# Two conditioned layers: convolution, grouped-query attention and gated feed-forward blocks

A Trainium2 kernel in Tile, and a series of changes to it. Each change is traced through the code, then its result is given.

The kernel runs a convolution layer and an attention layer over 256 context and 1024 latent tokens, each followed by a feed-forward block, with activations stored feature by token. Float32 operands are split into a rounded F32R part and a remainder, and `mm3` accumulates three matmul products per 128-row block in one PSUM bank. Background generators in `bgq` are advanced by `pump`, so that attention units, projections and normalisation are coded in alternation; `attn_stream` codes the scores of one unit beside the `values` of the unit before. Large SBUF tiles share one-slot tags such as `T4`, `T5` and `T6`, while PSUM is one tile of eight banks handed out by `set_banks` and `bank`, or for the scores by offsets in `sring`. Semaphores and slot waits are generated from the order in which the code accesses each tile and bank.

## The inputs

The reference program's inputs, by name, type and shape:

~~~text
x: float32 [1, 1024, 1024]
c: float32 [1, 1024]
ctx: float32 [1, 256, 1024]
c_ctx: float32 [1024]
w_mod: float32 [2, 1024, 6144]
b_mod: float32 [2, 6144]
norm_g: float32 [2, 4, 1024]
conv_w_pw1: float32 [1, 1024, 2048]
conv_b_pw1: float32 [1, 2048]
conv_w_dw: float32 [1, 31, 1024]
conv_b_dw: float32 [1, 1024]
conv_ln_g: float32 [1, 1024]
conv_ln_b: float32 [1, 1024]
conv_w_pw2: float32 [1, 1024, 1024]
conv_b_pw2: float32 [1, 1024]
attn_wq: float32 [1, 1024, 1024]
attn_wk: float32 [1, 1024, 256]
attn_wv: float32 [1, 1024, 256]
attn_wo: float32 [1, 1024, 1024]
attn_q_g: float32 [1, 64]
attn_k_g: float32 [1, 64]
ffn_w1: float32 [2, 1024, 2816]
ffn_w3: float32 [2, 1024, 2816]
ffn_w2: float32 [2, 2816, 1024]
~~~

## The kernel

This version passes the check below. Parts that the changes do not touch are left out, as marked.

~~~python
from contextlib import ExitStack, contextmanager
import numpy as np
import concourse.bass as bass
import concourse.tile as tile
from concourse import mybir
F32 = mybir.dt.float32
F32R = mybir.dt.float32r
I32 = mybir.dt.int32
AF = mybir.ActivationFunctionType
ALU = mybir.AluOpType
AX = mybir.AxisListType
P = 128
D = 1024
KT = D // P
CTX = 256
SEQ = 1024
TOK = CTX + SEQ
DFF = 2816
FT = DFF // P
GRP = 4
NH, NKV, HD = 16, 4, 64
CW = 31
PAD = CW // 2
NJ = TOK // P
EPS = 1e-6
MAGIC = float(0x5F3759DF)
CONST = (("cT", (KT, 2)), ("ident", (P,)), ("ones", (1,)), ("blk", (4,)), ("bmod", (2, 48)), ("ng", (2, 4, KT)),
         ("bpw1", (2 * KT,)), ("bcs", (KT * 8,)), ("selp", (8,)), ("chan", (16,)), ("lng", (KT,)), ("lnb", (KT,)), ("bpw2", (KT,)),
         ("qg", (2,)), ("kg", (2,)))
SIZES = (4, 4, 4, 4, 3, 3)
GROUPS = [list(range(sum(SIZES[:i]), sum(SIZES[:i + 1]))) for i in range(len(SIZES))]
PH = 8
NM = 5
CG = 8
NC_, NL = CTX // PH, SEQ // PH
UW = 2 + NC_ + 2 + NL + 2
OW = UW - 4
PIECES = {"C": (0, CTX), "L": (CTX, CTX + 512), "R": (CTX + 512, TOK)}
def segs_of(c0, c1):
    out = []
    if c0 < CTX:
        out.append((0, min(c1, CTX) - c0, 1))
    if c1 > CTX:
        out.append((max(c0, CTX) - c0, c1 - c0, 0))
    return out
class Kern:
    def __init__(self, tc, es, a):
        self.tc, self.nc, self.a = tc, tc.nc, a
        ep = es.enter_context
        self.cp = ep(tc.tile_pool(name="const", bufs=1))
        self.tp = ep(tc.tile_pool(name="sets", bufs=1))
        self.wp = ep(tc.tile_pool(name="w", bufs=3))
        self.sp = ep(tc.tile_pool(name="scr", bufs=3))
        self.pp = ep(tc.tile_pool(name="ps", bufs=1, space=bass.MemoryType.PSUM))
        self.dp = ep(tc.tile_pool(name="dr", bufs=1, space=bass.MemoryType.DRAM))
        self.ps = self.pp.tile([P, 8, 512], F32, tag="ps", name="ps")
        self.ring = {}
        self.set_banks(mm=[0, 1, 2], md=[3], st=[5, 6], cv=[4, 7])
        self.raws = [self.wp.tile([P, 1024], F32, tag=f"wr{i}", name=f"wr{i}", bufs=1) for i in range(2)]
        self.ri = 0
        self.bgq = []
        self.root = False
        self.tie = None
        self.pre = []
# ... lines 65 to 67 left out
        self.share, self.lo_dve = 0.0, 0.0
    def set_banks(self, **kw):
        self.banks = kw
        self.ring = {k: 0 for k in kw}
    def bank(self, kind):
        b = self.banks[kind]
        i = self.ring[kind]
        self.ring[kind] = i + 1
        return self.ps[:, b[i % len(b)], :]
    def T(self, tag, shape, dt=F32):
        return self.tp.tile(shape, dt, tag=tag, name=tag)
    def room(self):
        return self.sp.tile([P, 1024], F32, tag="q", name="q", bufs=1)
    def raw(self):
        self.ri += 1
        return self.raws[self.ri % len(self.raws)]
    def sm(self, n, dt=F32):
        return self.sp.tile([P, 512], dt, tag="sm", name="sm", bufs=3)[:, :n]
    def sb(self, n, dt=F32):
        return self.sp.tile([P, 512], dt, tag="sb", name="sb", bufs=4)[:, :n]
    def acc(self, n):
        return self.sp.tile([P, 512], F32, tag="acc", name="acc", bufs=2)[:, :n]
    def tiny(self, shape, name):
        return self.sp.tile(shape, F32, tag=name, name=name, bufs=2)
    @contextmanager
    def later(self, n=32):
        tc = self.tc
        p = tc.cur_priority
        tc.cur_priority = p + n
        yield
        tc.cur_priority -= n
    def pump(self, budget):
        self.credit += budget
        while self.credit > 0 and self.bgq:
            try:
                self.credit -= next(self.bgq[0])
            except StopIteration:
                self.bgq.pop(0)
        if not self.bgq:
            self.credit = 0.0
    def drain(self):
        self.pump(1e9)
    def wload(self, ap):
        nc = self.nc
        n = int(np.prod(ap.shape[1:]))
        raw = self.raw()[:, :n]
        hi = self.wp.tile([P, 1024], F32R, tag="wh", name="wh")[:, :n]
        lo = self.wp.tile([P, 1024], F32R, tag="wl", name="wl")[:, :n]
        nc.sync.dma_start(raw if len(ap.shape) == 2 else raw.rearrange("p (a b) -> p a b", a=ap.shape[1]), ap)
        nc.scalar.copy(hi, raw)
        self.share += self.lo_dve
        if self.share >= 1:
# ... lines 120 to 124 left out
    def load_raw(self, ap):
        raw = self.raw()
        self.nc.sync.dma_start(raw, ap)
        return raw
    def split(self, hi, lo, src, hi_eng="act"):
        nc = self.nc
        if hi_eng == "act":
            nc.scalar.copy(hi, src)
        else:
            nc.vector.tensor_copy(hi, src)
        nc.vector.tensor_tensor(lo, src, hi.bitcast(F32), op=ALU.subtract)
    def mm3(self, out, w, x, nk, n):
        nc = self.nc
        for k in range(nk):
            wh, wl = w(k)
            xh, xl = x(k)
            nc.tensor.matmul(out[:, :n], lhsT=wh, rhs=xh, start=k == 0, stop=False)
            nc.tensor.matmul(out[:, :n], lhsT=wh, rhs=xl, start=False, stop=False)
            nc.tensor.matmul(out[:, :n], lhsT=wl, rhs=xh, start=False, stop=k == nk - 1)
    def mm3s(self, outs, ws, x, nk, n):
        nc = self.nc
        for k in range(nk):
            xh, xl = x(k)
            for out, w in zip(outs, ws):
                wh, wl = w(k)
                nc.tensor.matmul(out[:, :n], lhsT=wh, rhs=xh, start=k == 0, stop=False)
                nc.tensor.matmul(out[:, :n], lhsT=wh, rhs=xl, start=False, stop=False)
                nc.tensor.matmul(out[:, :n], lhsT=wl, rhs=xh, start=False, stop=k == nk - 1)
    def projs(self, outs, waps, x, n):
        def cols(w):
            return lambda k: (w[0][:, k * P:(k + 1) * P], w[1][:, k * P:(k + 1) * P])
        ws = [cols(self.pre.pop(0) if self.pre else self.wload(w)) for w in waps]
        self.mm3s(outs, ws, x, KT, n)
    def proj(self, out, wap, x, n):
        hi, lo = self.pre.pop(0) if self.pre else self.wload(wap)
        self.mm3(
            out,
            lambda k: (hi[:, k * P:(k + 1) * P], lo[:, k * P:(k + 1) * P]),
            x, KT, n)
    @staticmethod
    def pairs(hi, lo, c0=0, c1=None):
        return lambda k: (hi[:, k, c0:c1], lo[:, k, c0:c1])
    def consts(self):
# ... lines 168 to 170 left out
        cst = self.cp.tile([P, n], F32, tag="cst", name="cst")
# ... lines 172 to 180 left out
        self.x1d = a["x1d"] if "x1d" in a else self.dp.tile([P, KT, TOK], F32, tag="x1d", name="x1d")
        self.x2d = a["x2d"] if "x2d" in a else self.dp.tile([P, KT, TOK], F32, tag="x2d", name="x2d")
        self.x3d = a["x3d"] if "x3d" in a else self.dp.tile([P, KT, SEQ], F32, tag="x3d", name="x3d")
        self.qsd = a["qsd"] if "qsd" in a else self.dp.tile([NKV, 4 * P, SEQ], F32, tag="qsd", name="qsd")
        self.ksd = a["ksd"] if "ksd" in a else self.dp.tile([2 * P, 2, TOK], F32, tag="ksd", name="ksd")
        self.od = self.dp.tile([P, KT, SEQ], F32, tag="od", name="od")
        self.vc = [self.dp.tile([CG, P, NC_], F32, tag=f"vc{k}", name=f"vc{k}") for k in range(KT)]
        self.vl = [self.dp.tile([CG, P, NL], F32, tag=f"vl{k}", name=f"vl{k}") for k in range(KT)]
        cs = self.cp.tile([P, KT, 2], F32, tag="cs", name="cs")
        nc.scalar.activation(cs, c["cT"], AF.Silu)
        self.cs = cs
        self.mod = [[self.cp.tile([P, 48], F32, tag=f"mod{l}{s}", name=f"mod{l}{s}") for s in range(2)]
# ... lines 193 to 208 left out
    def cond_row(self, cr):
        for s in range(2):
            self.nc.sync.dma_start(cr[s], self.a["crow"][:, 1024 * s:1024 * s + 1024].to_broadcast([P, 1024]))
            self.nc.scalar.activation(cr[s], cr[s], AF.Silu)
    def mod_dve(self, fs, cr, raws, junk):
        nc = self.nc
        def load(i):
            if i >= len(fs):
                return None
            raw = raws[i % len(raws)]
            if raw is None:
                raw = self.raw()
            nc.sync.dma_start(raw, self.a["wmodT"][0, fs[i]])
            return raw
# ... lines 223 to 233 left out
    def mod_half(self, l, fs, cr, raws, junk):
        nc = self.nc
        part = self.cp.tile([P, 2, 48], F32, tag="mpart", name="mpart")
        def load(i):
            if i < 2 * len(fs):
                h = i % 2 * 512
                if self.tie is not None:
                    nc.scalar.copy(raws[i % len(raws)][:, 0:1], self.tie[:, 0:1].bitcast(F32))
                nc.gpsimd.dma_start(raws[i % len(raws)], self.a["wmodT"][l, fs[i // 2]][:, h:h + 512])
# ... lines 243 to 258 left out
    def derive(self, l, which, streams=(0, 1)):
        nc = self.nc
        for s in streams:
            m, col = self.mod[l][s], self.col[l][s]
            for i in which:
                t = self.cp.tile([P, KT], F32, tag=f"col{l}{s}{i}", name=f"col{l}{s}{i}")
# ... lines 265 to 274 left out
    def rsqrt(self, v, m):
# ... lines 276 to 297 left out
        return r
    def stat(self, acc, n, rs=True, kind="st", sums=None, keep=None):
        nc = self.nc
        J, rem = (n + P - 1) // P, n % P
# ... lines 302 to 324 left out
    def sq_acc(self, acc, src, k):
        nc = self.nc
        n = src.shape[-1]
        if k == 0:
            nc.scalar.activation(acc, src, AF.Square)
            return
        sq = self.sb(n)
        nc.scalar.activation(sq, src, AF.Square)
        nc.vector.tensor_tensor(acc, acc, sq, op=ALU.add)
# ... lines 334 to 348 left out
    def halves(self, ta, tb, n):
        if ta == tb:
            t = self.T(ta, [P, 2, KT, n], F32R)
            return t[:, 0], t[:, 1]
        return self.T(ta, [P, KT, n], F32R), self.T(tb, [P, KT, n], F32R)
# ... lines 354 to 407 left out
    def split_u(self, k, g0=0, g1=CG):
        u2 = self.u2[k % 2]
        self.split(u2[:, 0, g0:g1], u2[:, 1, g0:g1], self.U[:, g0:g1])
    def conv_win(self, k):
        if k < KT:
            self.split(self.cwin[0], self.cwin[1], self.craw)
        if k + 1 < KT:
            self.nc.sync.dma_start(self.craw, self.a["wwin"][k + 1])
    def more_maps(self, ring):
        n = len(self.cw)
        self.cw = ring + [self.cw[(self.cwi + i) % n] for i in range(n)]
        self.cwi = 0
# ... lines 420 to 434 left out
    def conv(self):
        nc, c = self.nc, self.c
        for q in range(KT * CG):
# ... lines 438 to 442 left out
            if q == CG * (KT - 1):
                self.cvs = {}
                for b, t in (("C", "KB"), ("L", "T4"), ("R", "T5")):
                    self.cvs[b] = self.T(t, [P, KT, PIECES[b][1] - PIECES[b][0]])
                    for j in range(KT - 1):
# ... lines 448 to 451 left out
            for m in range(NM):
                wh, wl = ch[:, m * P:(m + 1) * P], cl[:, m * P:(m + 1) * P]
                if m < NM - 1:
                    nc.tensor.matmul(both, lhsT=wh, rhs=u2[:, :, g, m:m + OW], start=m == 0, stop=False)
                nc.tensor.matmul(o[:, :OW], lhsT=wl, rhs=u2[:, 0, g, m:m + OW], start=False, stop=False)
                if m == NM - 1:
                    nc.tensor.matmul(both, lhsT=wh, rhs=u2[:, :, g, m:m + OW], start=False, stop=True)
            nc.scalar.activation(v[:, g, :], o[:, :OW], AF.Identity, bias=c["bcs"][:, k * CG + g:k * CG + g + 1],
                                 scale=1.0)
            nc.vector.tensor_tensor(v[:, g, :], v[:, g, :], o[:, OW:2 * OW], op=ALU.add)
            if g == CG - 1:
                for d, o0, nn in ((self.vc, 0, NC_), (self.vl, 2 + NC_, NL)):
                    eng = nc.sync if k == KT - 1 else nc.scalar
                    if k == KT - 1 and d is self.vc:
                        for j in range(CG):
                            eng.dma_start(self.cvs["C"][16 * j:16 * j + 16, k, :], v[:, j, :NC_])
                    else:
                        eng.dma_start(d[k].rearrange("g q n -> q g n"), v[:, :, o0:o0 + nn])
# ... lines 470 to 472 left out
                self.conv_sum(v[:, CG - 2:] if k == KT - 1 else v, k)
            elif k == KT - 1:
                if g == 0:
                    sh = self.shift()
# ... lines 477 to 482 left out
    def conv_sum(self, v, k):
        nc = self.nc
        r = self.sm(OW) if k else self.vsum
        nc.vector.tensor_reduce(out=r, in_=v.rearrange("p g n -> p n g"), axis=AX.X, op=ALU.add)
        if k:
            nc.vector.tensor_tensor(self.vsum, self.vsum, r, op=ALU.add)
    def by_token(self, v):
        nc = self.nc
        ps = self.bank("st")
        m = self.sm(CTX)
        mv, shape = m.rearrange("p (s n) -> p s n", n=NC_), [P, PH, NC_]
        nc.vector.tensor_tensor(mv, v.unsqueeze(1).to_broadcast(shape),
                                self.c["selp"].unsqueeze(2).to_broadcast(shape), op=ALU.mult)
        nc.tensor.matmul(ps[:, :CTX], lhsT=self.c["ones"].to_broadcast([P, P]), rhs=m, start=True, stop=True)
        return ps[:, :CTX]
    def shift(self):
        nc, cv = self.nc, self.cvs["C"]
        self.part = self.tiny([P, NC_], "part")
        nc.vector.tensor_scalar(out=self.part, in0=self.vsum[:, :NC_], scalar1=KT / (KT - 1.0), scalar2=None,
                                op0=ALU.mult)
        self.about = self.by_token(self.part)
        self.cacc = self.acc(CTX)
        for k in range(KT - 1):
            self.centre(k)
            yield
    def centre(self, k):
        cv = self.cvs["C"][:, k, :]
        self.nc.vector.tensor_tensor(cv, cv, self.about, op=ALU.subtract)
        self.sq_acc(self.cacc, cv, k)
    def mean(self, b):
        nc = self.nc
        ps = self.bank("st")
        nn, o, s0 = {"L": (NL, 2 + NC_, 0), "R": (NL, 2 + NC_, 4)}[b]
        for i in range(4):
            nc.tensor.matmul(ps[:, i * nn:(i + 1) * nn], lhsT=self.c["selp"][:, s0 + i:s0 + i + 1].to_broadcast([P, P]),
                             rhs=self.vsum[:, o:o + nn], start=True, stop=True)
        return ps
    def load_cv(self, b, k):
        d = (self.vc if b == "C" else self.vl)[k].rearrange("g (c s) n -> (g c) (s n)", s=PH)
        n = PIECES[b][1] - PIECES[b][0]
        self.nc.sync.dma_start(self.cvs[b][:, k, :], d[:, 512:] if b == "R" else d[:, :n])
    def ln(self, b, stags, box):
        nc, c = self.nc, self.c
# ... lines 526 to 528 left out
        if b == "C":
            acc, dist = self.cacc, self.tiny([P, NC_], "dist")
            nc.vector.tensor_tensor(dist, self.vsum[:, :NC_], self.part, op=ALU.subtract)
            mean = self.by_token(dist)
            self.centre(KT - 1)
# ... lines 534 to 590 left out
        def load(q):
            nc.gpsimd.dma_start(xr[:, q % m:q % m + 2, :], xsrc[:, q:q + 2, c0:c0 + n])
# ... lines 593 to 612 left out
        def sink(k):
            self.sq_acc(acc, y[:, k, :], k)
            nc.gpsimd.dma_start(xdst[:, k, c0 - dcol:c1 - dcol], y[:, k, :])
# ... lines 616 to 632 left out
    def spread(self, r, pb):
        for j in range(4):
            with self.later(16):
                self.nc.tensor.transpose(pb[:, j * P:(j + 1) * P], r[:, j:j + 1].to_broadcast([P, P]), self.c["ident"])
        return pb
    def post_pre2(self, ybox, xv, ps, xdst, ftags, box, keep=False):
        nc = self.nc
        (y, yacc), more, xr = ybox
        accs = (yacc, *more)
        for i, acc in enumerate(accs):
            for j in range(4):
                with self.later():
                    nc.tensor.matmul(ps[:, 4 * i + j:4 * i + j + 1], lhsT=acc[:, j * P:(j + 1) * P],
                                     rhs=self.c["ones"], start=True, stop=True)
        ys = [ps[:, 4 * i:4 * i + 4] for i in range(3)]
        v = self.tiny([P, 16], "nv")[:, :4]
        nc.vector.tensor_scalar(out=v, in0=ys[0], scalar1=1.0 / D, scalar2=EPS, op0=ALU.mult, op1=ALU.add)
        r1 = self.rsqrt(v, 4)
        p1 = self.sm(512)
        nc.scalar.copy(p1, self.spread(r1, self.bank("st")))
        r2 = self.rsqrt(self.add_sq(ys, r1, xv), 4)
        p2 = self.spread(r2, self.bank("st"))
        yield self.pace
        hi, lo = self.halves(*ftags, 512)
        box.append((hi, lo))
        for k in range(KT):
            yk = y[:, k, :]
            nc.vector.scalar_tensor_tensor(out=yk, in0=yk, scalar=self.col[1][0][1][:, k:k + 1], in1=p1,
                                           op0=ALU.mult, op1=ALU.mult)
            nc.vector.tensor_tensor(yk, yk, xr[:, k, :], op=ALU.add)
            nc.gpsimd.dma_start(xdst[:, k], yk)
            self.apply(yk, p2, 1, 2, ((0, 512, 0),), hi, lo, k, xr[:, k, :] if keep else None)
            yield 2 * self.pace
# ... lines 666 to 690 left out
    def pairs_in(t):
        return [(t[:, i, 0], t[:, i, 1]) for i in range(2)]
    def ffn(self, l, fs, ytags, htags, boxes, tanh=False, parts=1, tail=None, fast=None):
# ... lines 694 to 700 left out
        def cols(w, o=0):
            return lambda k: (w[0][:, (o + k) * P:(o + k + 1) * P], w[1][:, (o + k) * P:(o + k + 1) * P])
# ... lines 703 to 740 left out
        def up_fast(ft):
# ... lines 742 to 750 left out
            def two(src, m=1024):
                hi = self.wp.tile([P, 1024], F32R, tag="wh", name="wh")[:, :m]
                lo = self.wp.tile([P, 1024], F32R, tag="wl", name="wl")[:, :m]
                self.split(hi, lo, src)
                return [cols((hi, lo), o) for o in range(0, m // P, 4)]
            def prod(out, w, x, first=True):
                for k in range(4):
                    (wh, wl), (bh, bl) = w(k), x(k)
                    skip = dict(skip_group_check=not first)
                    nc.tensor.matmul(out, lhsT=wh, rhs=bh, start=first and k == 0, stop=False, **skip)
                    nc.tensor.matmul(out, lhsT=wh, rhs=bl, start=False, stop=False, **skip)
                    nc.tensor.matmul(out, lhsT=wl, rhs=bh, start=False, stop=k == 3, **skip)
            def tt(o, u, v, op):
                nc.vector.tensor_tensor(o, u, v, op=op)
            X, Y, Z = self.bank("sx")[:, :n], self.bank("sy")[:, :n], self.bank("mm")[:, :n]
# ... lines 766 to 799 left out
        def w2(g, d2):
            o, G = GROUPS[g][0], len(GROUPS[g])
            return self.wload(self.a["w2"][l, d2, :, 2 * o * P:2 * (o + G) * P])
        def evict(g, out, j, d, c0, c1, sums=None):
            yd = ys[j][:, d, c0:c1]
            if g == 0:
                nc.scalar.copy(yd, out[:, :c1 - c0])
            else:
                nc.vector.tensor_tensor(yd, out[:, :c1 - c0], yd, op=ALU.add)
            if sums is not None:
                sums(yd, d)
        def down(g, d2, w, j):
            fts = GROUPS[g]
            G = len(fts)
            for dd in range(2):
                out = self.bank("mm")
                self.mm3(out, cols(w, dd * G), lambda k: slot[fts[k]][j], G, ns[j])
                evict(g, out, j, 2 * d2 + dd, 0, ns[j])
        def w2_last():
            o, G = GROUPS[-1][0], len(GROUPS[-1])
            src, ws = self.a["w2l"][l], []
            for i in range(KT * G // 8):
                ws.append(self.wload(src[i]))
            return [tuple(v[:, b % 8 * P:(b % 8 + 1) * P] for v in ws[b // 8]) for b in range(KT * G)]
        def last(ds, j, c0, c1, ws, sums):
            fts = GROUPS[-1]
            G = len(fts)
            outs = [self.bank("mm") for _ in ds]
            self.mm3s(outs, [lambda k, d=d: ws[d * G + k] for d in ds],
                      lambda k: [v[:, c0:c1] for v in slot[fts[k]][j]], G, c1 - c0)
            for d, out in zip(ds, outs):
                evict(len(GROUPS) - 1, out, j, d, c0, c1, sums)
# ... lines 832 to 842 left out
        G = len(GROUPS[-1])
# ... lines 844 to 864 left out
    def qk_pair(self, psE, psO, n, g, rope, wk, highs, sink, rq=None):
        nc, c = self.nc, self.c
        J = n // P
# ... lines 868 to 912 left out
    def qkv(self, h, col0, n, wk, rope=None, highs=()):
        nc, a, c = self.nc, self.a, self.c
        x = self.pairs(*h)
        lat0 = col0 - CTX
        highs = [] if wk is None else [wk[:, 6:8], *highs]
        if rope is not None:
            nc.gpsimd.dma_start(rope[:, 0, :n], a["cos"][:, lat0:lat0 + n])
            nc.gpsimd.dma_start(rope[:, 1, :n], a["sin"][:, lat0:lat0 + n])
        def ksink(i, v):
            nc.gpsimd.dma_start(self.ksd[:, i, col0:col0 + n].rearrange("(e p) t -> p e t", e=2), v)
        pe, po = self.bank("mm"), self.bank("mm")
        self.projs((pe, po), a["wk"], x, n)
        self.qk_pair(pe, po, n, c["kg"], rope, wk, highs, ksink)
        yield 5.0
        wv = [self.wload(a["wv"][q]) for q in range(2)]
        for j in range(n // P):
            out = self.bank("mm")
            self.mm3(out,
                     self.pairs(*h, j * P, (j + 1) * P),
# ... lines 932 to 934 left out
            ov = out[:, :256].rearrange("p (h d) -> p h d", d=HD)
            if jj >= 2 and len(self.vst) == 1:
                self.vst.append(self.T("HR", [P, NKV, NJ - 2, P], F32R))
            vh, vl = self.value(slice(None), jj)[:, :, 0:HD], self.value(slice(None), jj)[:, :, HD:P]
            nc.scalar.copy(vh, ov)
            nc.vector.tensor_tensor(vl, ov, vh.bitcast(F32), op=ALU.subtract)
            yield 0.5
        if rope is not None:
            for t in range(NKV):
                def qsink(i, v):
                    d = self.qsd[t, 2 * P * i:2 * P * (i + 1), lat0:lat0 + n]
                    nc.gpsimd.dma_start(d.rearrange("(e p) t -> p e t", e=2), v)
                pe, po = self.bank("mm"), self.bank("mm")
                self.proj(pe, a["wq"][2 * t], x, n)
                self.proj(po, a["wq"][2 * t + 1], x, n)
                self.qk_pair(pe, po, n, c["qg"], rope, wk, highs,
                             qsink,
                             self.rq[t][:, lat0 // P * 4:(lat0 + n) // P * 4])
                yield 5.0
    def value(self, t, j):
        return self.vst[0][:, t, j, :] if j < 2 else self.vst[1][:, t, j - 2, :]
    def load_k(self, t, kt, c0=0, c1=TOK):
        k = kt.bitcast(F32).rearrange("p (a t) -> p a t", a=2)
        for o in (0, HD):
            self.nc.gpsimd.dma_start(k[o:o + HD, :, c0:c1], self.ksd.rearrange("(r t) i c -> t r i c", t=NKV)[t, :, :, c0:c1])
    def load_q(self, t, qt):
        nc = self.nc
        self.qi += 1
        q = self.qroom[:, self.qi % 2 * 512:self.qi % 2 * 512 + 512]
        q = q.rearrange("p (h t) -> p h t", h=4)
        nc.gpsimd.dma_start(q, self.qsd[t].rearrange("(r h) t -> r h t", h=4)[:, :, qt * P:(qt + 1) * P])
        return q.bitcast(F32R)
    def scores(self, q, rq, kt, slots, Ps, sums):
        nc = self.nc
        for h in range(4):
            o = self.sring[self.si % len(self.sring)]
            self.si += 1
            sc = self.ps.rearrange("p b n -> p (b n)")[:, o:o + TOK]
            k0 = 0
            while k0 < TOK:
                w = min(512 - (o + k0) % 512, TOK - k0)
                for p in range(2):
                    nc.tensor.matmul(sc[:, k0:k0 + w], lhsT=q[:, h, :], rhs=kt[:, p * TOK + k0:p * TOK + k0 + w],
                                     start=p == 0, stop=p == 1)
                k0 += w
            mn = self.sp.tile([P, 8], F32, tag="mn", name="mn", bufs=4)[:, 0:1]
            pt = slots[h]
            nc.vector.tensor_scalar(out=pt, in0=sc, scalar1=rq[:, h:h + 1], scalar2=None, op0=ALU.mult, op1=ALU.min,
                                    accum_out=mn)
            nc.scalar.activation(pt, pt, AF.Exp, bias=mn, scale=-1.0, accum_out=sums[:, 0, h:h + 1])
            Ps.append(pt)
            yield 1.07
    def values(self, t, Ps, sums, dst, done):
        nc, c = self.nc, self.c
        av = self.bank("av")
        for j in range(NJ):
            tp = self.bank("pt")
            for h in range(4):
                nc.tensor.transpose(tp[:, h * P:(h + 1) * P], Ps[h][:, j * P:(j + 1) * P], c["ident"])
            ph, pl = self.ptring[self.ptslot % len(self.ptring)]
            self.ptslot += 1
            nc.scalar.copy(ph, tp)
            nc.vector.tensor_tensor(pl, tp, ph.bitcast(F32), op=ALU.subtract)
            with self.later(self.lav):
                nc.tensor.matmul(av, lhsT=self.value(t, j), rhs=ph, start=j == 0, stop=False)
                nc.tensor.matmul(av, lhsT=self.value(t, j), rhs=pl, start=False, stop=j == NJ - 1)
            yield 0.87
        r = sums[:, 1, :]
        nc.vector.reciprocal(r, sums[:, 0, :])
        rx = self.sb(256)
        nc.gpsimd.tensor_copy(rx.rearrange("p (h d) -> p h d", d=HD), r.unsqueeze(2).to_broadcast([P, 4, HD]))
        tmp = self.sb(256).rearrange("p (a q) -> p a q", q=P)
        v = av.rearrange("p (a b q) -> p a b q", b=2, q=P)
        for b, r, o in ((0, slice(0, 64), slice(64, 128)), (1, slice(64, 128), slice(0, 64))):
            nc.scalar.copy(tmp[r], v[o, :, b, :])
            nc.vector.tensor_tensor(dst[r], v[r, :, b, :], tmp[r], op=ALU.add)
        rb = self.bank("av")
        for a in range(2):
            nc.tensor.transpose(rb[:, a * P:(a + 1) * P], rx[:, a * P:(a + 1) * P], c["ident"])
        nc.vector.tensor_tensor(dst, dst, rb[:, 0:256].rearrange("p (a q) -> p a q", q=P), op=ALU.mult)
        done()
        yield 0.1
    def attn_stream(self, units, kts, dst_of, loaded=False):
        prev, cur, nq, Ps = None, None, None, []
        for n, (t, qt) in enumerate(units):
            if t != cur:
                if cur is not None and len(kts) == 1 or cur is None and not loaded:
                    self.load_k(t, kts[t % len(kts)])
                cur, kt = t, kts[t % len(kts)]
            q = nq or self.load_q(t, qt)
            nq = self.load_q(*units[n + 1]) if n + 1 < len(units) else None
            if len(kts) > 1 and n % 4 == 1 and t + 1 < NKV:
                self.load_k(t + 1, kts[(t + 1) % len(kts)])
            old = Ps
            free = [x for x in self.pring if not any(x is o for o in old)]
            slots = (free + old)[:4]
            turns = {4: (3, 3, 3, 2), 3: (4, 4, 3, 0), 2: (5, 6, 0, 0)}[min(len(free), 4)]
            Ps = []
            sums = self.sp.tile([P, 2, 4], F32, tag="sums", name="sums", bufs=3)
            sg = self.scores(q, self.rq[t][:, 4 * qt:4 * qt + 4], kt, slots, Ps, sums)
            for h in range(4):
                yield next(sg)
                if prev is not None:
                    for _ in range(turns[h]):
                        yield next(prev)
            for _ in sg:
                pass
            prev = self.values(t, Ps, sums, *dst_of(t, qt))
        yield from prev
    def build(self):
        nc, a, c = self.nc, self.a, None
        self.consts()
        c = self.c
        hs = {b: [] for b in PIECES}
        nv = CG * OW
        hr = self.T("HR", [P, KT * 512])
        cr = [hr[:, TOK + nv:TOK + nv + 1024], self.T("HV", [P, 1024])]
        xs = {"C": hr[:, :KT * CTX].rearrange("p (k n) -> p k n", k=KT), "L": self.T("T6", [P, KT, 512])}
        def load_x(b):
            for q in range(0, KT, 2):
                nc.sync.dma_start(xs[b][:, q:q + 2, :], a["xT"][:, q:q + 2, PIECES[b][0]:PIECES[b][1]])
        load_x("C")
        gC = self.norm_in(0, None, (None, "T1", "T1"), *PIECES["C"], hs["C"], xt=xs["C"])
        gL = self.norm_in(0, None, (None, "T2", "T3"), *PIECES["L"], hs["L"], xt=xs["L"])
        self.set_banks(mm=[0, 1, 2, 3], md=[4, 6], st=[4, 5, 6, 7])
        for s in range(2):
            col = self.col[0][s]
            col[0] = self.cp.tile([P, KT], F32, tag=f"col0{s}0", name=f"col0{s}0")
            col[("sh", 0)] = self.mod[0][s][:, 0:8]
        raws = [self.T(t, [P, 4, 1024]) for t in ("T4", "T5")] + [self.T("KB", [P, 2, 1024])]
        raws = [raws[i][:, j] for j in range(4) for i in range(3) if j < raws[i].shape[1]]
        def load_map(i):
            if i < 2 * KT:
                nc.sync.dma_start(raws[i % len(raws)], a["wmod"][i % 2 * KT + i // 2])
        for i in range(len(raws)):
            if i == 6:
# ... lines 1071 to 1073 left out
        for k in range(KT):
# ... lines 1075 to 1089 left out
            if k == 3:
                self.pre += [self.wload(a["pw1"][0]), self.wload(a["pw1"][KT])]
                xs["R"] = self.T("HS", [P, KT, 512])
                load_x("R")
                gR = self.norm_in(0, None, (None, "T4", "T5"), *PIECES["R"], hs["R"], xt=xs["R"])
                self.cond_row(cr)
            if k > 3:
# ... lines 1097 to 1157 left out
        def pp(b):
            return self.post_pre(0, *yv[b][0], a["xT"], self.x1d, *PIECES[b], 0, "HR", tags[b][2], fv[b])
# ... lines 1160 to 1189 left out
        def rest_R():
            yield from pp("R")
            yield from mods()
# ... lines 1193 to 1210 left out
        homes.append((t[:, 0], t[:, 1]))
        def final(l, y, src, dst, c0, c1, dcol, xtag, kind="st", eng=nc.gpsimd):
            segs = segs_of(c0, c1)
            def sink(k):
                eng.dma_start(dst[:, k, c0 - dcol:c1 - dcol], y[0][:, k, :])
            yield from self.post(l, 3, y[0], y[1], src, c0 - (CTX if l else 0), segs, sink, xtag, kind)
        hC, hL, hR = [], [], []
        xv = self.xv = [self.cp.tile([P, 4], F32, tag=f"xv{i}", name=f"xv{i}") for i in range(2)]
        def early():
            yield from final(0, zv["C"][0], self.x1d, self.x2d, *PIECES["C"], 0, "T2")
            yield from final(0, zv["L"][0], self.x1d, self.x2d, *PIECES["L"], 0, "T2")
            yield from self.norm_in(1, None, (None, "T2", "T2"), 0, CTX, hC, xt=zv["C"][0][0])
            self.vst = [self.T("HV", [P, NKV, 2, P], F32R)]
            self.rq = [self.cp.tile([P, SEQ // P * 4], F32, tag=f"rq{t}", name=f"rq{t}") for t in range(NKV)]
            yield from self.qkv(hC[0], 0, CTX, None)
            for _ in range(KT):
                yield next(gl)
        def late():
            yield from gl
            self.wk = self.T("T5", [P, 8, 512])
        gl = self.norm_in(1, None, (None, "T3", "T2"), CTX, CTX + 512, hL, xt=zv["L"][0][0], keep=xv[0])
        self.raws += [self.room(), room[:, 2048:3072], room[:, 3072:]]
        self.set_banks(mm=[0, 1, 2], sx=[3, 4], sy=[7], st=[5, 6])
        self.bgq.append(early())
        for i, us in enumerate(self.ffn(0, [(fv["R"][0], 512)], ("T1",), ("HS",), (zv["R"],), fast=fm)):
# ... lines 1236 to 1238 left out
            if i == FT + 4 * (len(GROUPS) - 1) - 1:
                self.drain()
                self.bgq.append(late())
                self.set_banks(mm=[0, 1, 2, 3], st=[5, 6], cv=[4, 7])
            self.pump((0.16 if i < FT + 4 * (len(GROUPS) - 1) else 0.65) * us)
        del self.raws[3:]
        self.drain()
        self.root = True
        hs = self.T("HS", [P, 4, 512])
        self.bgq.append(self.qkv(hL[0], CTX, 512, self.wk, hs[:, :2], (hs[:, 2:],)))
        self.pump(7)
        self.kub = self.T("KB", [P, 2 * TOK], F32R)
        self.load_k(0, self.kub, 0, CTX + 512)
        for _ in final(0, zv["R"][0], self.x1d, self.x2d, *PIECES["R"], 0, "T4", "cv"):
            pass
        for _ in self.norm_in(1, None, (None, "T4", "T6"), CTX + 512, TOK, hR, xt=zv["R"][0][0], kind="cv",
                              keep=self.xv[1]):
            pass
        self.pump(10)
        qr = self.qkv(hR[0], CTX + 512, 512, self.wk, self.wk[:, 0:2])
        next(qr)
        self.load_k(0, self.kub, CTX + 512, TOK)
        for _ in range(5):
            next(qr)
        self.drain()
        self.attention(final, qr)
    def attention(self, final, qr):
        nc, a, c = self.nc, self.a, self.c
        kbuf = self.T("T3", [P, 2 * TOK], F32R)
        pr1 = self.T("T1", [P, 3, TOK])
        prh = self.T("HS", [P, 4, TOK])
        ptt = self.T("T2", [P, 4, 2, 512], F32R)
        self.ptring = [(ptt[:, i, 0], ptt[:, i, 1]) for i in range(4)]
        self.ptslot = self.si = self.qi = 0
        del self.raws[2:]
        self.qroom = self.room()
        units = [(t, q) for t in range(NKV) for q in range(4)]
        self.olast = self.cp.tile([P, 2, P], F32, tag="olast", name="olast")
        def dst(q0):
            def of(t, q):
                if (t, q % 4) == (NKV - 1, 3):
                    return self.olast, lambda: None
                st = self.sb(256).rearrange("p (a q) -> p a q", q=P)
                def done():
                    nc.gpsimd.dma_start(self.od[:, 2 * t:2 * t + 2, q * P:(q + 1) * P], st)
                return st, done
            return of
        beside = dict(mm=[0, 1], pt=[5], st=[6], av=[7])
        alone = dict(pt=[5, 6], av=[7])
        self.set_banks(**beside)
        self.root = False
        self.lo_dve = 1.0
        self.sring = [TOK]
        self.pring = [pr1[:, 0], prh[:, 0], pr1[:, 1], prh[:, 1], pr1[:, 2], prh[:, 2], prh[:, 3]]
        self.rate = 0.8
        self.lav = 40
        self.bgq.append(qr)
        pr4 = None
        for us in self.attn_stream(units, (self.kub, kbuf), dst(0), True):
            if self.bgq:
                self.pump(self.rate * us)
            elif pr4 is None:
                pr4 = self.T("T5", [P, 3, TOK])
                self.pring = self.pring[:4] + [pr4[:, 0], pr4[:, 1], pr4[:, 2]] + self.pring[4:]
                self.set_banks(**alone)
                self.sring = [0, TOK]
        self.lav = 40
        self.lo_dve = 1.0
        self.set_banks(mm=[6], st=[6], pt=[5], av=[7])
        self.sring = [0, TOK]
        self.pring = [pr1[:, 0], pr4[:, 0], pr1[:, 1], pr4[:, 1], pr1[:, 2], pr4[:, 2]]
        self.bgq.append(self.attn_stream([(t, q + 4) for t, q in units], (self.kub,), dst(0)))
        def out_proj(q0, otag, tags, ytag, box, xtag):
            o = self.T(otag, [P, KT, 512])
            for q in range(4):
                n = 512 if q < 3 else 3 * P
                nc.gpsimd.dma_start(o[:, 2 * q:2 * q + 2, :n], self.od[:, 2 * q:2 * q + 2, q0:q0 + n])
            oh = self.T(tags[0], [P, KT, 512], F32R)
            ol = self.T(tags[1], [P, KT, 512], F32R)
            for k in range(KT - 2):
                self.split(oh[:, k, :], ol[:, k, :], o[:, k, :])
# ... lines 1320 to 1331 left out
            for k in range(KT):
                o = self.bank("mm")
                self.proj(o, a["wo"][k], self.pairs(oh, ol), 512)
                nc.scalar.copy(y[:, k, :], o)
                self.sq_acc(yacc, y[:, k, :], k)
                g = self.col[1][0][1][:, k:k + 1]
                w, p = (self.sm(512) for _ in range(2)) if k else more
                nc.scalar.activation(w, y[:, k, :], AF.Square, scale=g)
                nc.vector.scalar_tensor_tensor(out=p, in0=y[:, k, :], scalar=g, in1=xr[:, k, :],
                                               op0=ALU.mult, op1=ALU.mult)
                if k:
                    for m, t in zip(more, (w, p)):
                        nc.vector.tensor_tensor(m, m, t, op=ALU.add)
                yield 5.1
        yL, yR, fL, fR, zL, zR = [], [], [], [], [], []
        for us in out_proj(0, "HS", ("T6", "T3"), "T4", yL, "HS"):
            self.pump(0.4 * us)
        self.set_banks(mm=[0], st=[1, 6], pt=[5], av=[7])
        for _ in self.post_pre2(yL, self.xv[0], self.bank("mm"), self.x3d[:, :, 0:512], ("T6", "T3"), fL):
            pass
        self.set_banks(**beside)
        self.sring = [TOK]
        def tail_R():
            self.set_banks(mm=[0, 1, 2, 3], st=[5, 6])
            yield from out_proj(512, "T1", ("T2", "T5"), "T1", yR, "HR")
            yield from self.post_pre2(yR, self.xv[1], self.bank("st"), self.x3d[:, :, 512:], ("T2", "T5"), fR, True)
        self.lav = 100
        self.pace = 2
        self.bgq.append(tail_R())
        fm, fg = [], None
        for i, us in enumerate(self.ffn(1, [(fL[0], 512)], ("T4",), ("HS",), (zL,), tanh=True)):
            self.pump(0.95 * us)
            if i >= FT + 4 * (len(GROUPS) - 1) - 1:
                if fg is None:
                    self.drain()
                    homes = [p for t in ("T6", "T3") for p in self.pairs_in(self.T(t, [P, 2, 2, 4, 256], F32R))]
                    fg = self.forms(yR[2], homes, fm)
                next(fg, None)
        for _ in fg:
            pass
        self.set_banks(mm=[0, 1, 2], sx=[3, 4], sy=[7], st=[5, 6])
        out = a["out"]
        more = self.T("KB", [P, 2, 1024])
# ... lines 1375 to 1379 left out
        def last_rows():
            nonlocal sq, xr
            sq = self.T("HR", [P, KT, n])
            xr = self.T("T4", [P, 2, KT, n])
            for p in range(2):
                c0 = 512 + p * n
                for q in range(0, KT, 4):
                    nc.gpsimd.dma_start(xr[:, p, q:q + 4, :], self.x3d[:, q:q + 4, c0:c0 + n])
        def gate(yd, d):
            nc.scalar.activation(yd, yd, AF.Identity, scale=self.col[1][0][3][:, d:d + 1])
        def first(yd, d):
            self.sq_acc(yacc, yd, d)
            gate(yd, d)
        late = self.acc(CTX)
        s1 = []
        def second(yd, d):
            if d < 5:
                self.sq_acc(late, yd, d)
            else:
                nc.scalar.activation(sq[:, d, :], yd, AF.Square)
            gate(yd, d)
            for x in ([late] if d == 4 else [sq[:, d, :]] if d > 4 else []):
                if not s1:
                    s1.extend(self.bank("st") for _ in range(2))
                for j in range(2):
                    nc.tensor.matmul(s1[j][:, 0:1], lhsT=x[:, j * P:(j + 1) * P], rhs=c["ones"],
                                     start=d == 4, stop=d == KT - 1)
        def finish(p, y, sums):
            pb = self.bank("st")
            v = self.tiny([P, 16], "nv")[:, :2]
# ... lines 1410 to 1448 left out
NAMES = ("xT", "cst", "crow", "wmod", "wmodT", "pw1", "wwin", "pw2", "wq", "wk", "wv", "wo", "w1", "w3", "w2", "w2l",
         "cos", "sin")
def layout(x, c, ctx, c_ctx, w_mod, b_mod, norm_g,
           conv_w_pw1, conv_b_pw1, conv_w_dw, conv_b_dw, conv_ln_g, conv_ln_b, conv_w_pw2, conv_b_pw2,
           attn_wq, attn_wk, attn_wv, attn_wo, attn_q_g, attn_k_g, ffn_w1, ffn_w3, ffn_w2):
    A = np.asarray
    def feat(v):
        v = A(v)
        v = v.reshape(*v.shape[:-1], -1, P)
        return np.moveaxis(v, -1, 0)
    def wt(w):
        w = A(w)
        f = w.shape[1] // P
        return w.reshape(KT, P, f, P).transpose(2, 1, 0, 3).reshape(f, P, KT * P)
    def phases(v, axis=0):
        v = np.moveaxis(A(v), axis, 0)
        v = v.reshape(-1, PH, *v.shape[1:]).swapaxes(0, 1).reshape(v.shape)
        return np.moveaxis(v, 0, axis)
# ... lines 1467 to 1487 left out
    def heads(w):
        w = A(w).reshape(D, -1, 4, 32, 2)
        return wt(w.transpose(0, 1, 4, 3, 2).reshape(D, -1))
# ... lines 1491 to 1515 left out
def kernel(**inputs):
# ... lines 1517 to 1520 left out
    aps = {k: nc.dram_tensor("in_" + k, v.shape, mybir.dt.from_np(v.dtype), kind="ExternalInput").ap()
           for k, v in arrays.items()}
    aps["out"] = nc.dram_tensor("outT", (P, KT, SEQ), F32, kind="ExternalOutput").ap()
# ... lines 1524 to 1530 left out
~~~

## The check

Each version is built for the chip and then run in the instruction-level simulator with its race detector on. The run must end, and the outputs must be finite and agree with the reference within bounds. A version can fail by a data race (a PSUM bank conflict among them), a semaphore race, a deadlock, NaN or inf, wrong values, a read of memory that it has not written, or a refusal by the build. The simulator fills memory that was never written with NaN and refuses most reads of bytes that still belong to an earlier tile. Tile gives a tile its slot at its first write; tiles of one tag take their slots in the order in which the code first writes them, while other ready work may be reordered; a deadlock over slots is found when the kernel is built.

## Change 1, to the kernel above

~~~diff
--- before.py
+++ after.py
@@ -87,8 +87,8 @@
         return self.sp.tile([P, 512], dt, tag="sb", name="sb", bufs=4)[:, :n]
     def acc(self, n):
         return self.sp.tile([P, 512], F32, tag="acc", name="acc", bufs=2)[:, :n]
-    def tiny(self, shape, name):
-        return self.sp.tile(shape, F32, tag=name, name=name, bufs=2)
+    def tiny(self, shape, name, bufs=2):
+        return self.sp.tile(shape, F32, tag=name, name=name, bufs=bufs)
     @contextmanager
     def later(self, n=32):
         tc = self.tc
@@ -497,7 +497,7 @@
         return ps[:, :CTX]
     def shift(self):
         nc, cv = self.nc, self.cvs["C"]
-        self.part = self.tiny([P, NC_], "part")
+        self.part = self.tiny([P, NC_], "part", 1)
         nc.vector.tensor_scalar(out=self.part, in0=self.vsum[:, :NC_], scalar1=KT / (KT - 1.0), scalar2=None,
                                 op0=ALU.mult)
         self.about = self.by_token(self.part)
@@ -982,7 +982,10 @@
             nc.vector.tensor_scalar(out=pt, in0=sc, scalar1=rq[:, h:h + 1], scalar2=None, op0=ALU.mult, op1=ALU.min,
                                     accum_out=mn)
             nc.scalar.activation(pt, pt, AF.Exp, bias=mn, scale=-1.0, accum_out=sums[:, 0, h:h + 1])
-            Ps.append(pt)
+            pc = self.pcring[self.pci % 4]
+            self.pci += 1
+            nc.sync.dma_start(pc, pt)
+            Ps.append(pc)
             yield 1.07
     def values(self, t, Ps, sums, dst, done):
         nc, c = self.nc, self.c
@@ -990,7 +993,7 @@
         for j in range(NJ):
             tp = self.bank("pt")
             for h in range(4):
-                nc.tensor.transpose(tp[:, h * P:(h + 1) * P], Ps[h][:, j * P:(j + 1) * P], c["ident"])
+                nc.tensor.transpose(tp[:, h * P:(h + 1) * P].bitcast(F32R), Ps[h][:, j * P:(j + 1) * P].bitcast(F32R), self.idr)
             ph, pl = self.ptring[self.ptslot % len(self.ptring)]
             self.ptslot += 1
             nc.scalar.copy(ph, tp)
@@ -1268,11 +1271,17 @@
         pr1 = self.T("T1", [P, 3, TOK])
         prh = self.T("HS", [P, 4, TOK])
         ptt = self.T("T2", [P, 4, 2, 512], F32R)
+        pcs = self.T("T5", [P, 3, TOK])
+        pcs2 = self.T("T4", [P, 3, TOK])
+        self.pcring = [pcs[:, 0], pcs[:, 1], pcs[:, 2], pcs2[:, 0]]
+        self.pci = 0
         self.ptring = [(ptt[:, i, 0], ptt[:, i, 1]) for i in range(4)]
         self.ptslot = self.si = self.qi = 0
         del self.raws[2:]
         self.qroom = self.room()
         units = [(t, q) for t in range(NKV) for q in range(4)]
+        self.idr = self.cp.tile([P, P], F32R, tag="idr", name="idr")
+        nc.scalar.copy(self.idr, c["ident"])
         self.olast = self.cp.tile([P, 2, P], F32, tag="olast", name="olast")
         def dst(q0):
             def of(t, q):
@@ -1298,7 +1307,7 @@
             if self.bgq:
                 self.pump(self.rate * us)
             elif pr4 is None:
-                pr4 = self.T("T5", [P, 3, TOK])
+                pr4 = self.T("T6", [P, 3, TOK])
                 self.pring = self.pring[:4] + [pr4[:, 0], pr4[:, 1], pr4[:, 2]] + self.pring[4:]
                 self.set_banks(**alone)
                 self.sring = [0, TOK]
~~~

The change copies every probability tile by DMA into one of four `pcring` slots on `T5` and `T4`, transposes the copies as F32R with `idr`, moves `pr4` to `T6`, and gives `part` one buffer. Two things are to be checked: whether each `pcring` slot keeps its contents until `values` has made its last read of them, and whether `pcs`, `pcs2` and `pr4` fit between the other tiles of their tags.

`pci` advances by four per unit, so head h always goes to `pcring[h]`. `prev = self.values(...)` only makes a generator; its body starts at the first `next(prev)`, after `yield next(sg)` of the following unit has coded a new copy into `pcring[0]`. The earlier unit's transposes then read the later unit's head 0. Those values are wrong, but only a run would show it.

`Ps` now holds `pcring` views, so `free` is all of `pring` and `slots` is its first four entries. The first stream therefore never writes `pr4`. The single `T6` slot goes to `oh`, which `split` writes before `out_proj` can yield.

In the second stream head 3 fills `pr4[:, 1]`, and its copy goes to `pcs2[:, 0]`, which holds the single `T4` slot. That copy waits for `pr4`, and `pr4` waits for `oh`, read by all eight projections. Projection 1 needs bank 6 (`mm=[6]`), emptied by `nc.scalar.copy(y[:, k, :], o)`. `y` waits on `T4` for `pcs2`. The circle closes at build, before any value is computed.

Verdict: it deadlocks.

Result: the version deadlocked.

~~~text
DeadlockException: Deadlock detected!
Tile KB_21282 (needed by I-21290, InstDMACopy from kernel.py::116) is waiting for a slot of tag 'KB' (without tag= or offset=, a tile's tag is its name) of pool 'sets' (bufs=1); all of that tag's slots are held by KB_12756.
Tile HR_20032 (needed by I-20034, InstDMACopy from kernel.py::1338) is waiting for a slot of tag 'HR' (without tag= or offset=, a tile's tag is its name) of pool 'sets' (bufs=1); all of that tag's slots are held by HR_12675.
Tile q_21283 (needed by I-21295, InstDMACopy from kernel.py::116) is waiting for a slot of tag 'q' (without tag= or offset=, a tile's tag is its name) of pool 'scr' (bufs=1); all of that tag's slots are held by q_13574.
[cut]
~~~

## Change 2, to the kernel above

~~~diff
--- before.py
+++ after.py
@@ -87,8 +87,8 @@
         return self.sp.tile([P, 512], dt, tag="sb", name="sb", bufs=4)[:, :n]
     def acc(self, n):
         return self.sp.tile([P, 512], F32, tag="acc", name="acc", bufs=2)[:, :n]
-    def tiny(self, shape, name):
-        return self.sp.tile(shape, F32, tag=name, name=name, bufs=2)
+    def tiny(self, shape, name, bufs=2):
+        return self.sp.tile(shape, F32, tag=name, name=name, bufs=bufs)
     @contextmanager
     def later(self, n=32):
         tc = self.tc
@@ -497,7 +497,7 @@
         return ps[:, :CTX]
     def shift(self):
         nc, cv = self.nc, self.cvs["C"]
-        self.part = self.tiny([P, NC_], "part")
+        self.part = self.tiny([P, NC_], "part", 1)
         nc.vector.tensor_scalar(out=self.part, in0=self.vsum[:, :NC_], scalar1=KT / (KT - 1.0), scalar2=None,
                                 op0=ALU.mult)
         self.about = self.by_token(self.part)
@@ -982,7 +982,10 @@
             nc.vector.tensor_scalar(out=pt, in0=sc, scalar1=rq[:, h:h + 1], scalar2=None, op0=ALU.mult, op1=ALU.min,
                                     accum_out=mn)
             nc.scalar.activation(pt, pt, AF.Exp, bias=mn, scale=-1.0, accum_out=sums[:, 0, h:h + 1])
-            Ps.append(pt)
+            pc = self.pcring[self.pci % 4]
+            self.pci += 1
+            nc.sync.dma_start(pc, pt)
+            Ps.append(pc)
             yield 1.07
     def values(self, t, Ps, sums, dst, done):
         nc, c = self.nc, self.c
@@ -990,7 +993,7 @@
         for j in range(NJ):
             tp = self.bank("pt")
             for h in range(4):
-                nc.tensor.transpose(tp[:, h * P:(h + 1) * P], Ps[h][:, j * P:(j + 1) * P], c["ident"])
+                nc.tensor.transpose(tp[:, h * P:(h + 1) * P].bitcast(F32R), Ps[h][:, j * P:(j + 1) * P].bitcast(F32R), self.idr)
             ph, pl = self.ptring[self.ptslot % len(self.ptring)]
             self.ptslot += 1
             nc.scalar.copy(ph, tp)
@@ -1268,11 +1271,17 @@
         pr1 = self.T("T1", [P, 3, TOK])
         prh = self.T("HS", [P, 4, TOK])
         ptt = self.T("T2", [P, 4, 2, 512], F32R)
+        pcs = self.T("T5", [P, 3, TOK])
+        pcs2 = self.T("T4", [P, 3, TOK])
+        self.pcring = [pcs[:, 0], pcs[:, 1], pcs[:, 2], pcs2[:, 0]]
+        self.pci = 0
         self.ptring = [(ptt[:, i, 0], ptt[:, i, 1]) for i in range(4)]
         self.ptslot = self.si = self.qi = 0
         del self.raws[2:]
         self.qroom = self.room()
         units = [(t, q) for t in range(NKV) for q in range(4)]
+        self.idr = self.cp.tile([P, P], F32R, tag="idr", name="idr")
+        nc.scalar.copy(self.idr, c["ident"])
         self.olast = self.cp.tile([P, 2, P], F32, tag="olast", name="olast")
         def dst(q0):
             def of(t, q):
@@ -1298,12 +1307,14 @@
             if self.bgq:
                 self.pump(self.rate * us)
             elif pr4 is None:
-                pr4 = self.T("T5", [P, 3, TOK])
-                self.pring = self.pring[:4] + [pr4[:, 0], pr4[:, 1], pr4[:, 2]] + self.pring[4:]
+                pr4 = True
+                self.copies = [c[:, i] for c in [self.T(t, [P, 3, TOK]) for t in ("T5", "T4", "T6")] for i in range(3)]
                 self.set_banks(**alone)
                 self.sring = [0, TOK]
         self.lav = 40
         self.lo_dve = 1.0
+        self.copies = []
+        pr4 = self.T("T5", [P, 3, TOK])
         self.set_banks(mm=[6], st=[6], pt=[5], av=[7])
         self.sring = [0, TOK]
         self.pring = [pr1[:, 0], pr4[:, 0], pr1[:, 1], pr4[:, 1], pr1[:, 2], pr4[:, 2]]
~~~

The change sends every probability tile through the four-slot `pcring` to F32R transposes, builds a `self.copies` list, allocates `pr4` on `T5` after the first stream, and gives `part` one buffer. Two things are to be checked: whether the uses of `pcs` and `pcs2` stay apart from those of other `T5` and `T4` tiles, and whether each `pcring` slot stays intact until `values` has read it.

Each tag of `sets` has one slot. The first stream puts `pcs` on `T5` and `pcs2` on `T4`, and `scores` keeps copying into `pcring` in the second stream, so both stay held. The `self.copies` tiles are never written and take no slot. `pr4 = self.T("T5", [P, 3, TOK])` is a new tile. Since `Ps` starts empty, `free` is all of `pring`, and head 1 of the second stream's first unit writes `pr4[:, 0]`.

That head's copy goes to `pcs[:, 1]`. So `pr4` waits for `pcs` to leave `T5`, and `pcs` cannot leave before a copy that reads `pr4`. `T4` stops with it: `y` of `out_proj` waits for `pcs2`, whose next copy comes from `pr4[:, 1]`, and bank 6 stays full.

For the slots, `values` starts at the first `next(prev)`, after the next unit's head 0 has been copied into `pcring[0]`. The earlier unit would be transposed from the wrong probabilities. That second fault needs a run, while the deadlock is met when the kernel is built.

Verdict: it deadlocks.

Result: the version deadlocked.

~~~text
DeadlockException: Deadlock detected!
Tile KB_21285 (needed by I-21293, InstDMACopy from kernel.py::116) is waiting for a slot of tag 'KB' (without tag= or offset=, a tile's tag is its name) of pool 'sets' (bufs=1); all of that tag's slots are held by KB_12756.
Tile HR_20035 (needed by I-20037, InstDMACopy from kernel.py::1340) is waiting for a slot of tag 'HR' (without tag= or offset=, a tile's tag is its name) of pool 'sets' (bufs=1); all of that tag's slots are held by HR_12675.
Tile q_21286 (needed by I-21298, InstDMACopy from kernel.py::116) is waiting for a slot of tag 'q' (without tag= or offset=, a tile's tag is its name) of pool 'scr' (bufs=1); all of that tag's slots are held by q_13574.
[cut]
~~~

## Change 3, to the kernel above

~~~diff
--- before.py
+++ after.py
@@ -87,8 +87,8 @@
         return self.sp.tile([P, 512], dt, tag="sb", name="sb", bufs=4)[:, :n]
     def acc(self, n):
         return self.sp.tile([P, 512], F32, tag="acc", name="acc", bufs=2)[:, :n]
-    def tiny(self, shape, name):
-        return self.sp.tile(shape, F32, tag=name, name=name, bufs=2)
+    def tiny(self, shape, name, bufs=2):
+        return self.sp.tile(shape, F32, tag=name, name=name, bufs=bufs)
     @contextmanager
     def later(self, n=32):
         tc = self.tc
@@ -497,7 +497,7 @@
         return ps[:, :CTX]
     def shift(self):
         nc, cv = self.nc, self.cvs["C"]
-        self.part = self.tiny([P, NC_], "part")
+        self.part = self.tiny([P, NC_], "part", 1)
         nc.vector.tensor_scalar(out=self.part, in0=self.vsum[:, :NC_], scalar1=KT / (KT - 1.0), scalar2=None,
                                 op0=ALU.mult)
         self.about = self.by_token(self.part)
@@ -964,7 +964,7 @@
         q = q.rearrange("p (h t) -> p h t", h=4)
         nc.gpsimd.dma_start(q, self.qsd[t].rearrange("(r h) t -> r h t", h=4)[:, :, qt * P:(qt + 1) * P])
         return q.bitcast(F32R)
-    def scores(self, q, rq, kt, slots, Ps, sums):
+    def scores(self, q, rq, kt, slots, Ps, sums, moved=False):
         nc = self.nc
         for h in range(4):
             o = self.sring[self.si % len(self.sring)]
@@ -982,15 +982,24 @@
             nc.vector.tensor_scalar(out=pt, in0=sc, scalar1=rq[:, h:h + 1], scalar2=None, op0=ALU.mult, op1=ALU.min,
                                     accum_out=mn)
             nc.scalar.activation(pt, pt, AF.Exp, bias=mn, scale=-1.0, accum_out=sums[:, 0, h:h + 1])
+            if moved:
+                self.ci += 1
+                pc = self.copies[self.ci % len(self.copies)]
+                nc.sync.dma_start(pc, pt)
+                pt = pc
             Ps.append(pt)
             yield 1.07
-    def values(self, t, Ps, sums, dst, done):
+    def values(self, t, Ps, sums, dst, done, moved=False):
         nc, c = self.nc, self.c
         av = self.bank("av")
         for j in range(NJ):
             tp = self.bank("pt")
             for h in range(4):
-                nc.tensor.transpose(tp[:, h * P:(h + 1) * P], Ps[h][:, j * P:(j + 1) * P], c["ident"])
+                pt, to = Ps[h][:, j * P:(j + 1) * P], tp[:, h * P:(h + 1) * P]
+                if moved:
+                    nc.tensor.transpose(to.bitcast(F32R), pt.bitcast(F32R), self.idr)
+                else:
+                    nc.tensor.transpose(to, pt, c["ident"])
             ph, pl = self.ptring[self.ptslot % len(self.ptring)]
             self.ptslot += 1
             nc.scalar.copy(ph, tp)
@@ -1015,7 +1024,7 @@
         done()
         yield 0.1
     def attn_stream(self, units, kts, dst_of, loaded=False):
-        prev, cur, nq, Ps = None, None, None, []
+        prev, cur, nq, Ps, tail, shifted = None, None, None, [], None, False
         for n, (t, qt) in enumerate(units):
             if t != cur:
                 if cur is not None and len(kts) == 1 or cur is None and not loaded:
@@ -1028,18 +1037,28 @@
             old = Ps
             free = [x for x in self.pring if not any(x is o for o in old)]
             slots = (free + old)[:4]
+            moved = len(self.copies) > 0
+            if moved and len(free) == len(self.pring):
+                slots = [self.pring[(self.ci + 1 + h) % len(self.pring)] for h in range(4)]
             turns = {4: (3, 3, 3, 2), 3: (4, 4, 3, 0), 2: (5, 6, 0, 0)}[min(len(free), 4)]
             Ps = []
             sums = self.sp.tile([P, 2, 4], F32, tag="sums", name="sums", bufs=3)
-            sg = self.scores(q, self.rq[t][:, 4 * qt:4 * qt + 4], kt, slots, Ps, sums)
+            sg = self.scores(q, self.rq[t][:, 4 * qt:4 * qt + 4], kt, slots, Ps, sums, moved)
+            late = moved and shifted
             for h in range(4):
                 yield next(sg)
-                if prev is not None:
-                    for _ in range(turns[h]):
+                if late and h == 0:
+                    yield from tail or ()
+                elif prev is not None:
+                    for _ in range((0, 2, 3, 3)[h] if late else turns[h]):
                         yield next(prev)
             for _ in sg:
                 pass
-            prev = self.values(t, Ps, sums, *dst_of(t, qt))
+            if late:
+                tail = prev
+            shifted = moved
+            prev = self.values(t, Ps, sums, *dst_of(t, qt), moved)
+        yield from tail or ()
         yield from prev
     def build(self):
         nc, a, c = self.nc, self.a, None
@@ -1273,6 +1292,9 @@
         del self.raws[2:]
         self.qroom = self.room()
         units = [(t, q) for t in range(NKV) for q in range(4)]
+        self.idr = self.cp.tile([P, P], F32R, tag="idr", name="idr")
+        nc.scalar.copy(self.idr, c["ident"])
+        self.copies, self.ci = [], 0
         self.olast = self.cp.tile([P, 2, P], F32, tag="olast", name="olast")
         def dst(q0):
             def of(t, q):
@@ -1298,12 +1320,14 @@
             if self.bgq:
                 self.pump(self.rate * us)
             elif pr4 is None:
-                pr4 = self.T("T5", [P, 3, TOK])
-                self.pring = self.pring[:4] + [pr4[:, 0], pr4[:, 1], pr4[:, 2]] + self.pring[4:]
+                pr4 = True
+                self.copies = [c[:, i] for c in [self.T(t, [P, 3, TOK]) for t in ("T5", "T4", "T6")] for i in range(3)]
                 self.set_banks(**alone)
                 self.sring = [0, TOK]
         self.lav = 40
         self.lo_dve = 1.0
+        self.copies = []
+        pr4 = self.T("T5", [P, 3, TOK])
         self.set_banks(mm=[6], st=[6], pt=[5], av=[7])
         self.sring = [0, TOK]
         self.pring = [pr1[:, 0], pr4[:, 0], pr1[:, 1], pr4[:, 1], pr1[:, 2], pr4[:, 2]]
~~~

The change lets the first stream, once `qr` is done, copy probabilities into nine `self.copies` slots, transpose them as F32R and run `values` partly one unit later through `tail`. Two things are to be checked: whether a slot of `self.copies` is rewritten only after the delayed `values` has read it, and whether the `T5`, `T4` and `T6` tiles are allocated and given up without overlapping other users.

`scores` raises `self.ci` once per head. Unit n takes counts a+1 to a+4, unit n+1 a+5 to a+8, and head 0 of unit n+2 a+9, all modulo nine. `values` has eleven yields. Unit n+1 takes 2+3+3 = 8 of them for unit n, and `yield from tail or ()` takes the last three right after head 0 of unit n+2. That head used the ninth slot; a+10, unit n's first slot again, is written at head 1. Every rewrite is coded after the last read and waits for it. Three `sums` buffers cover units n to n+2. The first moved unit is not `late`, and 4+4+3 finishes the older `values`.

The list is built only when `bgq` is empty, so `qr` has coded its last reads of `wk` on `T5` and of the `hR` halves on `T4` and `T6`. All accesses to the copies lie inside the first stream. The new `pr4`, `y` and `oh` are first written after that loop, so each slot wait points backwards and no circle forms.

Verdict: it passes the check.

Result: the version passed the check.

## Change 4, on top of change 3

~~~diff
--- before.py
+++ after.py
@@ -1054,11 +1054,7 @@
                         yield next(prev)
             for _ in sg:
                 pass
-            if late:
-                tail = prev
-            shifted = moved
-            prev = self.values(t, Ps, sums, *dst_of(t, qt), moved)
-        yield from tail or ()
+            prev = self.values(t, Ps, sums, *dst_of(t, qt))
         yield from prev
     def build(self):
         nc, a, c = self.nc, self.a, None
~~~

The change removes the updates of `tail` and `shifted` and calls `values` without `moved`, so copied probabilities are transposed as F32 against `ident` during the next unit's scores. Two things are to be checked: whether `turns` runs each `values` generator to its end before `prev` is replaced, and whether each slot of `self.copies` holds its unit's probabilities until those transposes have read it.

`values` yields ten times for `j` and once after `done()`, eleven in all. `shifted` stays False, so `late` is False and the `elif` branch runs `turns[h]`. The first moved unit finds three free `pring` entries and runs 4+4+3+0 = 11. Later moved units find all seven free, because `old` holds copies, and run 3+3+3+2 = 11. The eleventh `next(prev)` passes `done()`, so nothing is left to code when `prev` is replaced. `yield from prev` finishes the last unit.

Unit n fills counts a+1 to a+4 modulo nine, and its `values` runs during unit n+1, which fills a+5 to a+8. Those eight slots are distinct. Head 0 of unit n+2 takes the ninth, and unit n's first slot is written again only at head 1, after all its transposes are coded. Each transpose waits for the copy that filled its slot, and each rewrite waits for the transposes. The copies are F32 tiles and `c["ident"]` is F32, so the operand types agree, and `idr` merely goes unread.

Verdict: it passes the check.

Result: the version passed the check.
